# A change to a kernel

A Trainium2 kernel in raw Bass. Each change is traced through the code before it is run; then its result is given, and at the end why.

## The inputs

From the reference program:

~~~python
D_MODEL = 2048
BATCH = 1
SEQ = 256
DEPTH = 1
F32 = jnp.float32
CHUNK = 64
N_META = 16
N_MIXERS = 3
CONV_WIDTH = 31
MLA_HEADS = D_MODEL // 128
MLA_Q_LORA = D_MODEL // 4
MLA_KV_LORA = D_MODEL // 8
MLA_NOPE = 128
MLA_ROPE = 64
MLA_V = 128
ROPE_THETA = 10000.0
Q_BLOCK = 128
HGRN_HEAD_DIM = 128
HGRN_HEADS = D_MODEL // HGRN_HEAD_DIM
HGRN_BLOCK = 16
N_EXPERTS = 32
N_GROUPS = 4
EXPERTS_PER_GROUP = N_EXPERTS // N_GROUPS
TOP_K = 2
EXPERT_FF = D_MODEL // 4
MOE_BLOCK = 256
DEEPNORM_ALPHA = (2 * DEPTH) ** 0.25
DEEPNORM_BETA = (8 * DEPTH) ** -0.25
N_CONV_LAYERS = len(range(0, DEPTH, N_MIXERS))
N_MLA_LAYERS = len(range(1, DEPTH, N_MIXERS))
N_HGRN_LAYERS = len(range(2, DEPTH, N_MIXERS))
LN_EPS = 1e-5
RMS_EPS = 1e-6
kernel_name = 'hybrid_chunk_causal_conv_mla_hgrn2_moe'
~~~

The reference program's inputs, by name, type and shape:

~~~text
x: float32 [1, 256, 2048]
meta_tokens: float32 [16, 2048]
ln_mix_g: float32 [1, 2048]
ln_mix_b: float32 [1, 2048]
ln_ffn_g: float32 [1, 2048]
ln_ffn_b: float32 [1, 2048]
conv_pw1_w: float32 [1, 2048, 4096]
conv_pw1_b: float32 [1, 4096]
conv_dw_w: float32 [1, 31, 2048]
conv_dw_b: float32 [1, 2048]
conv_ln_g: float32 [1, 2048]
conv_ln_b: float32 [1, 2048]
conv_pw2_w: float32 [1, 2048, 2048]
conv_pw2_b: float32 [1, 2048]
mla_wdq: float32 [0, 2048, 512]
mla_q_norm_g: float32 [0, 512]
mla_wuq: float32 [0, 512, 3072]
mla_wdkv: float32 [0, 2048, 320]
mla_kv_norm_g: float32 [0, 256]
mla_wukv: float32 [0, 256, 4096]
mla_wo: float32 [0, 2048, 2048]
hgrn_w_in: float32 [0, 2048, 8192]
hgrn_lb_logits: float32 [1, 2048]
hgrn_norm_g: float32 [0, 128]
hgrn_wo: float32 [0, 2048, 2048]
router_w: float32 [2048, 32]
router_b: float32 [32]
moe_w_gate: float32 [1, 32, 2048, 512]
moe_w_up: float32 [1, 32, 2048, 512]
moe_w_down: float32 [1, 32, 512, 2048]
~~~

## The kernel

This version passes the check below. Parts that the changes do not touch are left out, as marked.

~~~python
import concourse.bass as bass
from concourse import mybir
from concourse.bass import ds
from contextlib import ExitStack
D = 2048
SEQ = 256
META = 16
LEN = META + SEQ
TAPS = 31
E = 32
GROUPS = 4
PER = E // GROUPS
FF = 512
P = 128
KT = D // P
TT = SEQ // P
SLOTS = 64
BLOCKS = SEQ // SLOTS
ALPHA = 2.0 ** 0.25
LN_EPS = 1e-5
PAD = TAPS - 1 - META
PAR = 5 + TAPS
RING = 12
RAW = 4
PARTS = 4
W1_CHUNKS = 2 * KT
W_CHUNKS = W1_CHUNKS + KT
QUAD = 4
QUADS = E // QUAD
# ... lines 30 to 32 left out
BEGUN = 2
SUMMED = 4
# ... lines 35 to 40 stand in the diff
SHIFT_TILES = KT - 2
SHIFTED = ((0, 4), (4, 8), (8, 12), (12, 14))
SQUARED = ((0, 4), (4, 8), (14, 15), (8, 12), (12, 14), (15, 16))
NORMED = ((0, 1), (1, 2), (2, 4), (4, 8), (8, 12), (12, 16))
def build(nc, xT_in, x_in, par_in, w1, w2, b2, ln1_g, ln1_b, ln2_g, ln2_b, rw_in, rb_in, wg, wu, wd, out):
    f32, bf16, u32, i32 = mybir.dt.float32, mybir.dt.bfloat16, mybir.dt.uint32, mybir.dt.int32
    f32r = mybir.dt.float32r
    ALU, ACT, AX = mybir.AluOpType, mybir.ActivationFunctionType, mybir.AxisListType
    ctx = ExitStack()
    with ctx:
        def sb(name, shape, dt=f32):
            return ctx.enter_context(nc.sbuf_tensor(name, shape, dt))
        def sem(name):
            return ctx.enter_context(nc.semaphore(name))
# ... lines 55 to 66 left out
        hT = xT[:, :, 0:SEQ]
        s_lo = under("s_lo", [P, KT, SEQ])
        conv = sb("conv", [P, KT, SEQ])
        x_hi = under("x_hi", [P, KT, LEN])
# ... lines 71 to 78 stand in the diff
        terms_r = under("terms_r", [P, TERMS, SEQ])
        terms = sb("terms", [P, TERMS, SEQ])
# ... lines 81 to 83 left out
        ones = sb("ones", [P, P])
        mean_w = sb("mean_w", [P, P])
        ident = sb("ident", [P, P])
# ... lines 87 to 90 left out
        before = sb("before", [P, P], bf16)
        ones_b = sb("ones_b", [P, P], bf16)
        rw = sb("rw", [P, KT * E])
        logit_parts = glu_sig[:, 0, 0:SEQ]
        norm_tmp = glu_sig[:, 1, 0:TT]
        rb = sb("rb", [P, E])
        stats = sb("stats", [P, TT, 4, 6])
        mv = sb("mv", [P, TT, 2])
        rstd = sb("rstd", [P, TT])
# ... lines 100 to 114 stand in the diff
        picked = sb("picked", [P, E])
        routed = sb("routed", [P, TT, E], bf16)
        rank = sb("rank", [P, TT, E])
        weight = sb("weight", [P, TT, E])
# ... lines 119 to 123 left out
        slot_no = sb("slot_no", [P, BLOCKS, SLOTS])
        pick = sb("pick", [P, TT, QUAD, SLOTS], f32r)
# ... lines 126 to 137 stand in the diff
        wd_end = wd.rearrange("e (f p) n -> e p f n", p=P)
        ps = ctx.enter_context(nc.psum_tensor("ps", [P, 8, 512], f32))
        def running(j):
            bank = 7 - j % 2
# ... lines 142 to 151 stand in the diff
        arrived_odd = sem("arrived_odd")
        first_used = sem("first_used")
        freed = [sem(f"freed{s}") for s in range(RING)]
        xT_in_s = [sem("xT_lo"), sem("xT_hi")]
        par_s, x_s, b2_s, gain_s, bias_s, rw_s, rb_s = (
            sem(n) for n in ("par_in", "x_in", "b2_in", "gain_in", "bias_in", "rw_in", "rb_in"))
# ... lines 158 to 162 left out
        w_used = sem("w_used")
        primed = sem("primed")
# ... lines 165 to 174 left out
        shift_ps, shifted = sem("shift_ps"), sem("shifted")
        centred = sem("centred")
        squared = sem("squared")
        var_in = sem("var_in")
# ... lines 179 to 181 left out
        pool_steps = sem("pool_steps")
        scaled = sem("scaled")
# ... lines 184 to 193 stand in the diff
        logit_sum = sem("logit_sum")
        scores_s = sem("scores")
# ... lines 196 to 199 left out
        weighted = sem("weighted")
# ... lines 201 to 203 left out
        x_sb = sem("x_sb")
# ... lines 205 to 215 left out
        total_0 = sem("total_0")
# ... lines 217 to 220 left out
        def wait(eng, s, value):
            if isinstance(value, int) and value <= 0:
                return
            eng.wait_ge(s, value)
# ... lines 225 to 277 left out
        def _(sp):
# ... lines 279 to 289 left out
            def pw2_chunk(k):
                n = W1_CHUNKS + k
                low_made(sp, n - RAW)
                sp.dma_start(ring[:, raw_slot(n), :], w2[k * P:(k + 1) * P, :]).then_inc(arrived[raw_slot(n)], 16)
# ... lines 294 to 299 stand in the diff
            for part in range(2):
                sp.dma_start(b2_rows[part:part + 1, :].bitcast(f32).rearrange("o (p k) -> o p k", k=KT),
                             b2_parts[:, part, :].bitcast(f32)).then_inc(b2_rows_s, 16)
            for k in range(RAW):
# ... lines 304 to 317 stand in the diff
                        for c in (2 * a, 2 * a + 1):
# ... lines 319 to 325 left out
                    src = w_v[ds(e, 1), a, :, :].rearrange("o p n -> (o p) n")
                    if (kind, a) == ("gate", 0) and in_advance(n):
                        continue
                    if (kind, a) == ("gate", 0) and not n_is_first(n):
                        odd = q % 2
                        sp.wait_ge(first_used, n)
# ... lines 332 to 335 left out
                    if in_halves(n) and kind != "down":
                        for half in range(2):
                            if (a, half) == (0, 1):
                                sp.wait_ge(first_used, n + 1)
# ... lines 340 to 382 left out
        def _(pool):
# ... lines 384 to 429 left out
            def shift_tiles(a, b):
                pool.wait_ge(kept, b)
                pool.wait_ge(shifted, 1)
                part = conv[:, a:b, :]
                nc.gpsimd.tensor_tensor(part, part, shift.rearrange("p (o t) -> p o t", o=1)
                                        .broadcast_to([P, b - a, SEQ]), ALU.subtract).then_inc(centred, 1)
            def inverse_root(count, dst, var):
                pool.wait_ge(var_ready, count)
                nc.gpsimd.tensor_tensor(dst, var, minus_half[:, 0:dst.shape[1]], ALU.pow).then_inc(root_made, 1)
# ... lines 439 to 449 left out
            for n in range(W1_CHUNKS + 2, W_CHUNKS):
# ... lines 451 to 462 stand in the diff
                cols = slice(c * 512, (c + 1) * 512)
                pool.wait_ge(scaled_r, c + 1)
                nc.gpsimd.tensor_tensor(result[:, 1, cols], result[:, 1, cols], bias[:, cols], ALU.add
                                        ).then_inc(out_pool, 1)
        @block.scalar
        def _(act):
            def preload(func):
                act.preload_act_table(func)
            def high(n, c):
                act.wait_ge(arrived[raw_slot(c)], 16 * (n - c) // RAW + 16 * (c // RAW) + 16)
                wait(act, w_used, n - PARTS + 1)
# ... lines 474 to 476 left out
            for half in range(2):
                high(half, half)
                act.wait_ge(xT_in_s[half], 16)
# ... lines 480 to 484 left out
            def gates_of(i):
                for j in range(4):
                    tile = 4 * i + j
                    last = isinstance(tile, int) and tile == KT - 1
                    at = tile * PAR
# ... lines 490 to 535 left out
            for c, (a, b) in enumerate(SQUARED):
# ... lines 537 to 540 left out
                nc.scalar.activation(squares[:, a:b, :], conv[:, a:b, :], ACT.Square).then_inc(squared, 1)
# ... lines 542 to 544 left out
            act.wait_ge(var_in, 1)
            nc.scalar.activation(rstd_c, var_c, ACT.Sqrt).then_inc(root, 1)
            preload(ACT.Silu)
            for k in range(KT):
# ... lines 549 to 551 left out
                nc.scalar.activation(conv[:, k, :], conv[:, k, :], ACT.Silu,
                                     scale=par[:, k * PAR + 3:k * PAR + 4],
# ... lines 554 to 580 stand in the diff
                    chunk_used(act, UP_END, n + 1)
                    wait(act, mid_done, n)
                    nc.scalar.activation(act_sb, ps_gu[:, q % 2 * 256:q % 2 * 256 + 256], ACT.Silu).then_inc(act_done, 1)
                    if q == QUAD - 1 and ends:
                        break
                    if q == QUAD - 1:
                        copy_x(i + 1)
                    chunk_used(act, DOWN_END, n + 1)
                    wait(act, add_ps, 8 * (2 * i + q // 2))
# ... lines 590 to 595 stand in the diff
            late = load_late(act)
# ... lines 597 to 624 left out
        def _(dve):
            n_step, n_root = [0], [0]
            def done(ins):
                n_step[0] += 1
                ins.then_inc(step, 1)
                dve.wait_ge(step, n_step[0])
# ... lines 631 to 662 left out
            def conv_tile(tile):
# ... lines 664 to 680 left out
                nc.vector.tensor_tensor(rest, sums_ab[0], rest, ALU.add).then_inc(taps, 1)
                dve.wait_ge(taps, count + DVE_TAPS + 1)
                if tile == KT - 1:
                    nc.vector.tensor_tensor(conv[:, tile, :], sums_ab[1], rest, ALU.add).then_inc(taps, 1)
                    return
                nc.vector.tensor_tensor(sums_ab[1], sums_ab[1], rest, ALU.add).then_inc(taps, 1)
                dve.wait_ge(taps, count + DVE_TAPS + 2)
                if tile >= SHIFT_TILES:
                    dve.wait_ge(shifted, 1)
                    nc.vector.tensor_tensor(conv[:, tile, :], sums_ab[1], shift, ALU.subtract).then_inc(taps, 1)
                elif tile == 0:
                    nc.vector.tensor_copy(total_c, sums_ab[1]).then_inc(taps, 1)
                else:
                    nc.vector.tensor_tensor(total_c, sums_ab[1], total_c, ALU.add).then_inc(taps, 1)
            make_u(0)
            for tile in range(KT):
                conv_tile(tile)
                if tile == 4:
# ... lines 699 to 704 stand in the diff
                a, b = NORMED[c]
                dve.wait_ge(centred, 4)
                part = conv[:, a:b, :]
                done(nc.vector.tensor_tensor(part, part, over_tiles(mean_sb, a, b), ALU.subtract))
            def scale_tiles(c):
                a, b = NORMED[c]
                part = conv[:, a:b, :]
                nc.vector.tensor_tensor(part, part, over_tiles(rstd_c, a, b), ALU.mult).then_inc(scaled, 1)
            def split_tiles(c):
                a, b = NORMED[c]
                dve.wait_ge(silu_c, b)
                nc.vector.tensor_copy(s_hi[:, a:b, :], conv[:, a:b, :]).then_inc(s_hi_s, 1)
                dve.wait_ge(s_hi_s, c + 1)
                nc.vector.tensor_tensor(s_lo[:, a:b, :], conv[:, a:b, :], s_hi[:, a:b, :].bitcast(f32),
                                        ALU.subtract).then_inc(s_lo_s, 1)
            dve.wait_ge(sums, 1)
            done(nc.vector.tensor_copy(mean_sb, ps_mean))
            done(nc.vector.tensor_tensor(newton, ps_mean, mean_sb, ALU.mult))
# ... lines 723 to 728 stand in the diff
            done(nc.vector.reciprocal(rstd_c, rstd_c))
# ... lines 730 to 733 left out
            for c in range(2, len(NORMED)):
                centre_tiles(c)
# ... lines 736 to 807 stand in the diff
                    sel[:, t, :].rearrange("p (g e) -> p g e", g=GROUPS),
                    gmark[:, t, :].rearrange("p (g o) -> p g o", o=1).broadcast_to([P, GROUPS, PER]), ALU.add)
            done(ins)
# ... lines 811 to 831 stand in the diff
                    pick[:, :, :, :],
                    slot_no[:, ds(block_of(QUAD * i), 1), :].rearrange("p (o i) s -> p o i s", o=1)
# ... lines 834 to 840 stand in the diff
                ins = nc.vector.tensor_scalar(more[:, b:b + 1], most[:, :], float(b * SLOTS), float(QUADS),
                                              ALU.is_gt, ALU.mult)
            done(ins)
            done(nc.vector.reduce_sum(quads_f[:, 0:1], more[:, :], AX.X))
            done(nc.vector.tensor_scalar(quads_f[:, 1:2], quads_f[:, 0:1], -1.0, None, ALU.add))
            done(nc.vector.tensor_scalar(quads_f[:, 2:3], quads_f[:, 0:1], 16.0, -24.0, ALU.mult, ALU.add))
# ... lines 847 to 852 stand in the diff
                                                   scale=1.0, scalar=0.0, op0=ALU.mult, op1=ALU.add,
                                                   accum_out=gates[:, k, t:t + 1]).then_inc(step, 1)
                    n_step[0] += 1
                    dve.wait_ge(step, n_step[0])
            done(nc.vector.tensor_tensor(gsum[:, :], gates[:, 0, :], gates[:, 1, :], ALU.add))
            done(nc.vector.reciprocal(gsum[:, :], gsum[:, :]))
            for k in range(2):
                ins = nc.vector.tensor_tensor(gates[:, k, :], gates[:, k, :], gsum[:, :], ALU.mult)
# ... lines 861 to 866 left out
            def add_rows(adds, banks):
                for k in banks:
                    dve.wait_ge(add_ps, adds + k + 1)
                    part = h[:, k // 4, k % 4 * 512:(k % 4 + 1) * 512]
                    nc.vector.tensor_tensor(part, part, ps_add[:, k % 2, :], ALU.add).then_inc(added, 1)
            def quad(i, ends=False, adds=None):
# ... lines 873 to 875 left out
                wait(dve, pT_ps, 2 * i)
                nc.vector.tensor_tensor(
                    pick_w[:, :, :, :], pick[:, :, :, :].bitcast(f32),
                    weight[:, :, ds(expert_of(QUAD * i), QUAD)].rearrange("p t (i o) -> p t i o", o=1)
                    .broadcast_to([P, TT, QUAD, SLOTS]), ALU.mult).then_inc(weighted, 1)
# ... lines 881 to 890 stand in the diff
                    combines = q % 2 == 0 and not (q == 0 and isinstance(i, int))
                    dve.wait_ge(act_done, n + 1)
                    wait(dve, midT_ps, n)
                    up = 256 - q % 2 * 256
                    nc.vector.tensor_tensor(mid, act_sb, ps_gu[:, up:up + 256], ALU.mult).then_inc(mid_done, 1)
# ... lines 896 to 902 left out
                    if q % 2 == 1:
                        dve.wait_ge(pT_ps, pair + 1)
                        wait(dve, add_ps, 8 * pair)
                        nc.vector.tensor_copy(pickT[:, :, :], ps_pT.rearrange("p (t c) -> p t c", t=TT)
# ... lines 907 to 912 stand in the diff
                                          ps_y[SLOTS:P, :, :].rearrange("p b n -> p (b n)")).then_inc(y_sb[1], 1)
# ... lines 914 to 932 left out
            def end_add(c):
                cols = slice(c * 512, (c + 1) * 512)
# ... lines 935 to 983 left out
        def _(pe):
# ... lines 985 to 1026 left out
            def squares_part(c):
                pe.wait_ge(squared, c + 1)
                for k in range(*SQUARED[c]):
                    mm = nc.tensor.matmul(ps_var, mean_w[:, :], squares[:, k, :], start=(k == 0),
# ... lines 1031 to 1039 left out
            nc.tensor.matmul(ps_shift, mean_w[:, :], total_c, start=True, stop=True).then_inc(shift_ps, 1)
            pe.wait_ge(b2_rows_s, 32)
# ... lines 1042 to 1047 stand in the diff
            for bank in range(2):
                prime_x(bank)
            pe.wait_ge(shifted, 1)
# ... lines 1051 to 1055 left out
            squares_part(5).then_inc(sums, 1)
            prime_x(3)
# ... lines 1058 to 1064 stand in the diff
            mm.then_inc(primed, 1)
            def pw2_part(t, k):
# ... lines 1067 to 1070 left out
                for at, (part, nb) in enumerate(order):
# ... lines 1072 to 1076 left out
                    mm = nc.tensor.matmul(ps[:, 4 * t + nb, :], s_part[:, k, t * P:(t + 1) * P],
                                          ring_r[:, slot, nb * 512:(nb + 1) * 512],
                                          start=False, stop=(k == KT - 1 and part == 2))
                    if k == KT - 1 and part == 2 and at < len(order) - (1 if t == 1 else 0):
                        mm.then_inc(pw2, 1)
                return mm
            for step_k in range(KT + PW2_LEAD):
# ... lines 1084 to 1088 left out
                if step_k >= PW2_LEAD:
                    k = step_k - PW2_LEAD
# ... lines 1091 to 1119 stand in the diff
            nc.tensor.matmul(ps[:, 2, E:2 * E], before[:, :], routed[:, 1, :], start=False, stop=True)
            nc.tensor.matmul(ps[:, 3, 0:E], ones_b[:, :], routed[:, 0, :], start=True, stop=False)
            nc.tensor.matmul(ps[:, 3, 0:E], ones_b[:, :], routed[:, 1, :], start=False, stop=True
                             ).then_inc(ranks_ps, 1)
            def gather(i, banks):
                pe.wait_ge(picked_s, i + 1)
                for b in banks:
                    wait(pe, x_sb, 8 * i + b - 1)
                    for kk in range(2):
                        for at, (part, t) in enumerate(((h_hi, 0), (h_hi, 1), (h_lo, 0), (h_lo, 1))):
                            mm = nc.tensor.matmul(ps_x[:, b % 2, kk * 256:(kk + 1) * 256],
                                                  part[:, t, 2 * b + kk, :],
# ... lines 1132 to 1137 stand in the diff
                pe.wait_ge(y_sb[0], rows)
                pe.wait_ge(y_sb[1], rows)
                pe.wait_ge(pT_sb, pairs)
                for k in banks:
                    t, cb = k // 4, k % 4
                    wait(pe, added, adds + max(k - 1, 0))
# ... lines 1144 to 1149 left out
            def end_down(c, n):
# ... lines 1151 to 1158 left out
                for f in range(4):
                    for g in range(2):
                        mm = nc.tensor.matmul(ps_y[g * SLOTS:(g + 1) * SLOTS, c % 2, 0:256],
# ... lines 1162 to 1173 left out
            def quad(i, ends=False, adds=None):
                if adds is None:
                    adds = 16 * i - 8 if not ends else last_adds
                for q in range(QUAD):
# ... lines 1178 to 1184 left out
                    for m in range(4):
# ... lines 1186 to 1201 left out
                        if q == 0:
                            pe.wait_ge(x_sb, 8 * i + 2 * m + 2)
                        for c in range(4):
                            for hh in range(2):
                                mm = nc.tensor.matmul(
# ... lines 1207 to 1210 left out
                        if m == 1:
                            mm.then_inc(first_used, 1)
# ... lines 1213 to 1219 stand in the diff
                        pe.wait_ge(weighted, i + 1)
                        wait(pe, pT_sb, pair)
                        for t in range(TT):
                            mm = nc.tensor.transpose(ps_pT[:, t * P:(t + 1) * P],
                                                     pick_w[:, t, q - 1:q + 1, :].rearrange("p i s -> p (i s)"),
                                                     ident[:, :])
                        mm.then_inc(pT_ps, 1)
# ... lines 1227 to 1229 left out
                    wait(pe, midT_sb, n)
                    for c in range(2):
                        src = mid[:, c * P:(c + 1) * P] if ends and q == QUAD - 1 else mid[:, c::2]
                        mm = nc.tensor.transpose(ps_mid[:, c * P:(c + 1) * P], src, ident[:, :])
                    mm.then_inc(midT_ps, 1)
# ... lines 1235 to 1247 left out
                    wait(pe, y_sb[0], n)
                    wait(pe, y_sb[1], n)
                    for f in range(4):
                        s = 8 + f
                        landed(8 + f // 2 * 2, n)
                        for nb in range(2):
                            for g in range(2):
                                mm = nc.tensor.matmul(ps_y[g * SLOTS:(g + 1) * SLOTS, nb, :],
                                                      midT[:, f % 2, (f // 2) * SLOTS:(f // 2 + 1) * SLOTS],
                                                      ring[:, s, g * 1024 + nb * 512:g * 1024 + (nb + 1) * 512],
# ... lines 1258 to 1266 stand in the diff
            late = load_late(pe)
            late_adds = load_late_adds(pe)
# ... lines 1269 to 1278 left out
def kernel(**inputs):
# ... lines 1280 to 1289 left out
    rw = inp["router_w"].reshape(KT, P, E).transpose(1, 0, 2).reshape(P, KT * E)
# ... lines 1291 to 1304 left out
~~~

## The check

Each version is built for the chip and then run in the instruction-level simulator with its race detector on. The run must end, and the outputs must be finite and agree with the reference within bounds. A version can fail by a data race, a semaphore race, a deadlock, NaN or inf, wrong values, a read of memory that it has not written, or a refusal by the build. The simulator fills memory that was never written with NaN and refuses most reads of bytes that still belong to an earlier tile. The race detector takes semaphore waits and drains, with what follows from them, as order. Queue order serves between TensorE's matmuls and transposes, except in the row-tile case below; on another engine it does not order a compute instruction's write after an earlier compute instruction's read, whatever the distance. It also counts as data races, when nothing orders them, two engines on one PSUM bank and 32-partition quadrant, reads included; two matmuls from different row tiles of one tiling mode into one bank and quadrant; and two Pool instructions in which different Q7 cores both read or both write the same 16 partitions, the cores being counted from each operand's start partition. A wait on an engine's compute instruction covers its earlier compute instructions. Most reads of SBUF or PSUM bytes last written under another tensor's name are refused, padding included.

## Change 1, to the kernel above

~~~diff
--- before.py
+++ after.py
@@ -35,6 +35,7 @@
 DVE_TAPS = TAPS - BEGUN - SUMMED
 AHEAD = 8
 WARM = 22
+AFTER_LOGITS = 12
 TERMS = 17
 PAIR_OF = (0, 1, 2, 1)
 TILE_OPS = DVE_TAPS + 3
@@ -71,8 +72,12 @@
         h = sb("h", [P, TT, D])
         gain_bias_r = under("gain_bias_r", [P, 2, D])
         b2_rows = gain_bias_r[0:2, 1, :]
-        gain_bias = sb("gain_bias", [P, 2, D])
-        gain, bias = gain_bias[:, 0, :], gain_bias[:, 1, :]
+        h_lo_all = sb("h_lo_all", [P, 2, D])
+        gain, bias = (conv[:, 8 * a:8 * a + 8, :].rearrange("p k t -> p (k t)") for a in range(2))
+        gain_cols, bias_cols = sb("gain_cols", [P, KT]), sb("bias_cols", [P, KT])
+        gain_k, bias_k = sb("gain_k", [P, KT]), sb("bias_k", [P, KT])
+        row_sums = sb("row_sums", [P, 2, E])
+        offset = sb("offset", [P, TT, E])
         par = sb("par", [P, KT * PAR])
         glu_sig = sb("glu_sig", [P, 2, LEN])
         u = sb("u", [P, 2, PAD + LEN])
@@ -100,15 +105,11 @@
         score = sb("score", [P, TT, E])
         sel = sb("sel", [P, TT, E])
         top8 = sb("top8", [P, TT, GROUPS, 8])
-        gscore = sb("gscore", [P, TT, GROUPS])
         gbest = sb("gbest", [P, TT])
-        gmark = sb("gmark", [P, TT, GROUPS])
-        gfirst = sb("gfirst", [P, TT])
         grank = sb("grank", [P, GROUPS])
         sel_in = sb("sel_in", [P, TT, E])
         best = sb("best", [P, TT, 8])
         best_at = sb("best_at", [P, TT, 8], u32)
-        best_f = sb("best_f", [P, TT, 2])
         hot = sb("hot", [P, 2, TT, E])
         gates = sb("gates", [P, 2, TT])
         gsum = sb("gsum", [P, TT])
@@ -126,12 +127,13 @@
         pick_w = sb("pick_w", [P, TT, QUAD, SLOTS])
         pickT = sb("pickT", [P, TT, P])
         h_hi = terms_r[:, 0:16, :].rearrange("p (t b) (a n) -> p t (b a) n", t=TT, a=2)
-        h_lo = s_lo[:, :, :].rearrange("p (t b) (a n) -> p t (b a) n", t=TT, a=2)
+        h_lo = gain_bias_r[:, :, :].rearrange("p t (k n) -> p t k n", n=P)
         def by_k(t, g):
             return h[:, t, g * 1024:(g + 1) * 1024].rearrange("p (n c) -> p c n", c=8)
-        xgT = gain_bias[:, :, :].rearrange("p a (k i s) -> p (a k) i s", i=QUAD, s=SLOTS)
+        xgT = conv[:, :, :].rearrange("p k (i s) -> p k i s", i=QUAD)
         y_all = sb("y", [P, D])
         y = y_all[:, :]
+        bias_rw = pick_w[:, :, :, :].rearrange("p t i s -> p (t i s)")
         act_sb, mid = u[:, 0, 0:256], u[:, 1, 0:256]
         midT = par[:, 0:256].rearrange("p (c s) -> p c s", c=2)
         result = ring[:, 0:TT, :]
@@ -142,10 +144,20 @@
             return ps[:, bank, 0:SEQ], ps[:, bank, SEQ:2 * SEQ]
         def products_of(j):
             return terms[:, SUMMED * (j % 2):SUMMED * (j % 2) + SUMMED, :]
+        ps_sums = ps[:, 5, SEQ:SEQ + 2 * E]
+        ps_raw = ps[:, 6, 0:TT * E].rearrange("p (t e) -> p t e", t=TT)
+        ps_score, ps_hot, ps_rank0 = (ps[:, 7, a * TT * E:(a + 1) * TT * E].rearrange("p (t e) -> p t e", t=TT)
+                                      for a in range(3))
+        small = 3 * TT * E
+        gscore, gmark = (ps[:, 7, small + a * TT * GROUPS:small + (a + 1) * TT * GROUPS]
+                         .rearrange("p (t g) -> p t g", t=TT) for a in range(2))
+        gfirst = ps[:, 7, small + 2 * TT * GROUPS:small + 2 * TT * GROUPS + TT]
+        best_f = ps[:, 7, small + 32:small + 32 + 2 * TT].rearrange("p (t k) -> p t k", t=TT)
         ps_shift, ps_mean, ps_var = ps[:, 5, 0:SEQ], ps[:, 5, 0:SEQ], ps[:, 4, 0:SEQ]
         ps_end = ps[:, 4:6, :]
         ps_gain = ps[:, 0:3, :]
         SCALED_BANK = (6, 7, 3, 4)
+        ROWS_BANK = (6, 4)
         ps_gu, ps_mid, ps_pT = ps[:, 0, :], ps[:, 1, 0:256], ps[:, 1, 256:512]
         ps_y, ps_x, ps_add = ps[:, 2:4, :], ps[:, 4:6, :], ps[:, 6:8, :]
         arrived = [sem(f"arrived{s}") for s in range(RING)]
@@ -184,10 +196,14 @@
         silu_c = sem("silu_c")
         pw2 = sem("pw2")
         step = sem("step")
-        h_ready = sem("h_ready")
+        cols_s = sem("cols_in")
+        rows_sum_in, sums_ps, sums_sb = sem("rows_sum_in"), sem("sums_ps"), sem("sums_sb")
+        raw_sb = sem("raw_sb")
+        rows_ps = sem("rows_ps")
+        normed = sem("normed")
         hT_ps = sem("hT_ps")
         hT_sb = sem("hT_sb")
-        h_hi_0, h_lo_0, h_split_1 = sem("h_hi_0"), sem("h_lo_0"), sem("h_split_1")
+        h_hi_s, h_lo_s = sem("h_hi"), sem("h_lo")
         logits_T = sem("logits_T")
         logits = sem("logits")
         logit_sb = sem("logit_sb")
@@ -294,6 +310,13 @@
             xT_v = xT_in.rearrange("(k p) t -> p k t", p=P)
             pw1_chunks(0, xT_v)
             sp.dma_start(b2_cols[:, :], b2.rearrange("o (p k) -> (o p) k", k=KT)).then_inc(b2_s, 16)
+            sp.dma_start(rw[:, :], rw_in).then_inc(rw_s, 16)
+            sp.dma_start(rb[:, :], rb_in.broadcast_to([P, E])).then_inc(rb_s, 16)
+            for dst, src in ((gain_cols, ln1_g), (bias_cols, ln1_b)):
+                sp.dma_start(dst[:, :], src.rearrange("o (k p) -> p (o k)", p=P)).then_inc(cols_s, 16)
+            for dst, src in ((gain_k, ln1_g), (bias_k, ln1_b)):
+                sp.dma_start(dst[:, :].rearrange("p (g c) -> p g c", g=2),
+                             src.rearrange("o (g p c) -> p (o g) c", g=2, c=8)).then_inc(cols_s, 16)
             with sp.Fori(1, KT // 4) as i:
                 pw1_chunks(i)
             sp.wait_ge(b2_lo, 1)
@@ -304,14 +327,8 @@
                 pw2_chunk(k)
             sp.wait_ge(w_used, W1_CHUNKS)
             sp.dma_start(h[:, :, :], x_in.rearrange("(t p) d -> p t d", p=P)).then_inc(x_s, 16)
-            sp.dma_start(gain, ln1_g.broadcast_to([P, D])).then_inc(gain_s, 16)
-            sp.dma_start(rw[:, :], rw_in).then_inc(rw_s, 16)
-            sp.dma_start(rb[:, :], rb_in.broadcast_to([P, E])).then_inc(rb_s, 16)
             for k in range(RAW, KT):
                 pw2_chunk(k)
-                if k == RAW + 3:
-                    sp.wait_ge(primed, 1)
-                    sp.dma_start(bias, ln1_b.broadcast_to([P, D])).then_inc(bias_s, 16)
             def expert_chunks(n, e, q, ends=False):
                 for kind, a, s in LOADS:
                     if ends and kind == "down":
@@ -451,12 +468,13 @@
                 low(n, n % 4)
             for t in range(TT):
                 inverse_root(1 + t, rstd[:, t:t + 1], mv[:, t, 1:2])
-            pool.wait_ge(h_hi_0, 2)
-            pool.wait_ge(w_used, W_CHUNKS)
-            for g in range(2):
+            pool.wait_ge(primed, 1)
+            for n in range(4):
+                t, g = n % 2, n // 2
                 part = slice(8 * g, 8 * g + 8)
-                nc.gpsimd.tensor_tensor(h_lo[:, 0, part, :], by_k(0, g), h_hi[:, 0, part, :].bitcast(f32),
-                                        ALU.subtract).then_inc(h_lo_0, 1)
+                pool.wait_ge(h_hi_s, n + 1)
+                nc.gpsimd.tensor_tensor(h_lo[:, t, part, :], by_k(t, g), h_hi[:, t, part, :].bitcast(f32),
+                                        ALU.subtract).then_inc(h_lo_s, 1)
             inverse_root(1 + TT, rstd[:, :], mv[:, :, 1])
             pool.wait_ge(bias2_s, 16)
             for c in range(4):
@@ -554,27 +572,42 @@
                                      bias=par[:, k * PAR + 4:k * PAR + 5]).then_inc(silu_c, 1)
             for n in range(W1_CHUNKS + PARTS + 1, W_CHUNKS):
                 high(n, n)
+            preload(ACT.Sigmoid)
+            for n in range(4 * TT):
+                if n < 7:
+                    act.wait_ge(pw2, n + 1)
+                else:
+                    act.wait_ge(w_used, W_CHUNKS)
+                nc.scalar.activation(h[:, n // 4, n % 4 * 512:(n % 4 + 1) * 512], ps[:, n, :], ACT.Copy
+                                     ).then_inc(raw_sb, 1)
             for n in range(4):
                 t, half = n // 2, n % 2
-                if n == 2:
-                    for g in range(2):
-                        nc.scalar.activation(h_hi[:, 0, 8 * g:8 * g + 8, :], by_k(0, g), ACT.Copy).then_inc(h_hi_0, 1)
-                    act.wait_ge(logits, 1)
-                    nc.scalar.activation(logit_parts[:, 0:P], ps[:, 0, 0:P], ACT.Copy).then_inc(logit_sb, 1)
                 act.wait_ge(hT_ps, n + 1)
                 nc.scalar.activation(hT[:, 8 * half:8 * half + 8, t * P:(t + 1) * P],
                                      ps[:, 4 * t + 2 * half:4 * t + 2 * half + 2, :]
                                      .rearrange("p b (k c) -> p (b k) c", c=P), ACT.Copy).then_inc(hT_sb, 1)
-            preload(ACT.Sigmoid)
+            act.wait_ge(logits, 1)
+            nc.scalar.activation(logit_parts[:, 0:P], ps[:, 0, 0:P], ACT.Copy).then_inc(logit_sb, 1)
+            def high_rows(n):
+                t, g = n % 2, n // 2
+                act.wait_ge(normed, t + 1)
+                nc.scalar.activation(h_hi[:, t, 8 * g:8 * g + 8, :], by_k(t, g), ACT.Copy).then_inc(h_hi_s, 1)
+            high_rows(0)
             act.wait_ge(logit_sum, 1)
-            nc.scalar.activation(score[:, :, :], score[:, :, :], ACT.Sigmoid).then_inc(scores_s, 1)
+            nc.scalar.activation(ps_score, ps_raw, ACT.Sigmoid).then_inc(scores_s, 1)
+            nc.scalar.activation(score[:, :, :], ps_raw, ACT.Sigmoid).then_inc(scores_s, 1)
+            for n in range(1, 4):
+                high_rows(n)
             preload(ACT.Silu)
             def copy_x(i):
                 chunk_used(act, UP_END, QUAD * i)
                 for b in range(8):
                     act.wait_ge(x_ps, 8 * i + b + 1)
-                    nc.scalar.activation(xgT[:, 2 * b:2 * b + 2, :, :], ps_x[:, b % 2, :].rearrange(
-                        "p (k i s) -> p k i s", k=2, s=SLOTS), ACT.Copy).then_inc(x_sb, 1)
+                    for k in (2 * b, 2 * b + 1):
+                        ins = nc.scalar.activation(xgT[:, k, :, :].rearrange("p i s -> p (i s)"),
+                                                   ps_x[:, b % 2, k % 2 * 256:(k % 2 + 1) * 256], ACT.Identity,
+                                                   scale=gain_k[:, k:k + 1], bias=bias_k[:, k:k + 1])
+                    ins.then_inc(x_sb, 1)
             def quad(i, ends=False):
                 for q in range(QUAD):
                     n = QUAD * i + q
@@ -590,6 +623,7 @@
                     half = slice(q % 2 * SLOTS, (q % 2 + 1) * SLOTS)
                     nc.scalar.activation(y[half, 0:1024], ps_y[0:SLOTS, :, :].rearrange("p b n -> p (b n)"), ACT.Copy
                                          ).then_inc(y_sb[0], 1)
+            act.wait_ge(cols_s, 64)
             copy_x(0)
             quad(0)
             quads = load_quads(act)
@@ -699,6 +733,12 @@
                     dve.wait_ge(b2_hi, 1)
                     nc.vector.tensor_tensor(b2_parts[:, 1, :], b2_cols[:, :], b2_parts[:, 0, :].bitcast(f32),
                                             ALU.subtract).then_inc(b2_lo, 1)
+                    dve.wait_ge(rw_s, 16)
+                    dve.wait_ge(cols_s, 64)
+                    rw_k = rw[:, :].rearrange("p (k e) -> p k e", e=E)
+                    for cols, dst in ((bias_cols, bias_rw.rearrange("p (k e) -> p k e", e=E)), (gain_cols, rw_k)):
+                        nc.vector.tensor_tensor(dst, rw_k, cols[:, :].rearrange("p (k o) -> p k o", o=1)
+                                                .broadcast_to([P, KT, E]), ALU.mult).then_inc(rows_sum_in, 1)
             def over_tiles(row, a, b):
                 return row.rearrange("p (o t) -> p o t", o=1).broadcast_to([P, b - a, SEQ])
             def centre_tiles(c):
@@ -723,6 +763,8 @@
             dve.wait_ge(sums, 2)
             nc.vector.scalar_tensor_tensor(out=var_c, in0=ps_var, scalar=LN_EPS, in1=newton,
                                            op0=ALU.add, op1=ALU.subtract).then_inc(var_in, 1)
+            dve.wait_ge(sums_ps, 1)
+            nc.vector.tensor_copy(row_sums[:, :, :].rearrange("p a e -> p (a e)"), ps_sums).then_inc(sums_sb, 1)
             for c in range(2):
                 centre_tiles(c)
             dve.wait_ge(root, 1)
@@ -736,72 +778,57 @@
                 scale_tiles(c)
                 split_tiles(c - 1)
             split_tiles(len(NORMED) - 1)
-            def norm_stats(t, src, bank_done):
+            def norm_stats(t):
                 for c in range(4):
-                    bank_done(c)
-                    ins = nc.vector.bn_stats(stats[:, t, c, :], src[:, c])
+                    dve.wait_ge(raw_sb, 4 * t + c + 1)
+                    ins = nc.vector.bn_stats(stats[:, t, c, :], h[:, t, c * 512:(c + 1) * 512])
                 done(ins)
                 done(nc.vector.bn_aggr(mv[:, t, :], stats[:, t, :, :].rearrange("p c s -> p (c s)")))
                 nc.vector.tensor_scalar(mv[:, t, 1:2], mv[:, t, 1:2], LN_EPS, None, ALU.add).then_inc(var_ready, 1)
+            def logit_offset(t):
                 inverse_root(rstd[:, t:t + 1], mv[:, t, 1:2], norm_tmp)
-            def norm_apply(t, ready, src, scaled_by_gain, dst):
-                first = []
-                for c in range(5):
-                    if c < 4:
-                        nc.vector.scalar_tensor_tensor(out=scaled_by_gain[:, c, :], in0=src[:, c, :],
-                                                       scalar=mv[:, t, 0:1], in1=gain[:, c * 512:(c + 1) * 512],
-                                                       op0=ALU.subtract, op1=ALU.mult).then_inc(step, 1)
-                        n_step[0] += 1
-                        first.append(n_step[0])
-                    if c > 0:
-                        cols = slice((c - 1) * 512, c * 512)
-                        dve.wait_ge(step, first[c - 1])
-                        nc.vector.scalar_tensor_tensor(out=dst[:, cols], in0=scaled_by_gain[:, c - 1, :],
-                                                       scalar=rstd[:, t:t + 1], in1=bias[:, cols],
-                                                       op0=ALU.mult, op1=ALU.add).then_inc(ready, 1)
-            dve.wait_ge(gain_s, 16)
-            dve.wait_ge(bias_s, 16)
-            for t in range(TT):
-                def bank_done(c):
-                    if 4 * t + c < 7:
-                        dve.wait_ge(pw2, 4 * t + c + 1)
-                    else:
-                        dve.wait_ge(w_used, W_CHUNKS)
-                norm_stats(t, ps[:, 4 * t:4 * t + 4, :], bank_done)
-                banks = ps[:, 4 * t:4 * t + 4, :]
-                norm_apply(t, h_ready, banks, banks, h[:, t, :])
-            dve.wait_ge(h_ready, 4 * TT)
-            for g in range(2):
-                nc.vector.tensor_copy(h_hi[:, 1, 8 * g:8 * g + 8, :], by_k(1, g)).then_inc(h_split_1, 1)
-            for g in range(2):
-                part = slice(8 * g, 8 * g + 8)
-                dve.wait_ge(h_split_1, g + 1)
-                nc.vector.tensor_tensor(h_lo[:, 1, part, :], by_k(1, g), h_hi[:, 1, part, :].bitcast(f32), ALU.subtract
-                                        ).then_inc(h_split_1, 1)
+                done(nc.vector.tensor_scalar(offset[:, t, :], row_sums[:, 1, :], mv[:, t, 0:1], rstd[:, t:t + 1],
+                                             ALU.mult, ALU.mult))
+                done(nc.vector.tensor_tensor(offset[:, t, :], row_sums[:, 0, :], offset[:, t, :], ALU.subtract))
+            def normalise(t):
+                dve.wait_ge(hT_ps, 2 + 2 * t)
+                nc.vector.tensor_scalar(h[:, t, :], h[:, t, :], mv[:, t, 0:1], rstd[:, t:t + 1],
+                                        ALU.subtract, ALU.mult).then_inc(normed, 1)
+            dve.wait_ge(sums_sb, 1)
+            norm_stats(0)
+            logit_offset(0)
+            norm_stats(1)
+            normalise(0)
+            logit_offset(1)
+            normalise(1)
             dve.wait_ge(logits, 2)
             nc.vector.tensor_copy(logit_parts[:, P:2 * P], ps[:, 1, 0:P]).then_inc(logit_sb, 1)
             dve.wait_ge(logits_T, 1)
-            nc.vector.tensor_reduce(score[:, :, :], ps[:, 2, 0:SEQ].rearrange("p (t g e) -> p t e g", t=TT, g=4),
-                                    AX.X, ALU.add).then_inc(logit_sum, 1)
+            done(nc.vector.tensor_reduce(ps_raw, ps[:, 2, 0:SEQ].rearrange("p (t g e) -> p t e g", t=TT, g=4),
+                                         AX.X, ALU.add))
+            for t in range(TT):
+                ins = nc.vector.scalar_tensor_tensor(out=ps_raw[:, t, :], in0=ps_raw[:, t, :], scalar=rstd[:, t:t + 1],
+                                                     in1=offset[:, t, :], op0=ALU.mult, op1=ALU.add)
+            ins.then_inc(logit_sum, 1)
             dve.wait_ge(consts, N_CONSTS)
             dve.wait_ge(rb_s, 16)
             dve.wait_ge(scores_s, 1)
             rb_b = rb[:, :].rearrange("p (o e) -> p o e", o=1).broadcast_to([P, TT, E])
-            done(nc.vector.tensor_tensor(sel[:, :, :], score[:, :, :], rb_b, ALU.add))
+            done(nc.vector.tensor_tensor(sel[:, :, :], ps_score, rb_b, ALU.add))
             for t in range(TT):
                 for g in range(GROUPS):
                     ins = nc.vector.max(top8[:, t, g, :], sel[:, t, g * PER:(g + 1) * PER])
             done(ins)
-            done(nc.vector.tensor_tensor(gscore[:, :, :], top8[:, :, :, 0], top8[:, :, :, 1], ALU.add))
-            done(nc.vector.tensor_reduce(gbest[:, :], gscore[:, :, :], AX.X, ALU.max))
+            done(nc.vector.tensor_reduce(gscore, top8[:, :, :, 0:2], AX.X, ALU.add))
+            done(nc.vector.tensor_reduce(gbest[:, :], gscore, AX.X, ALU.max))
             gb = gbest[:, :].rearrange("p (t o) -> p t o", o=1).broadcast_to([P, TT, GROUPS])
             gr = grank[:, :].rearrange("p (o g) -> p o g", o=1).broadcast_to([P, TT, GROUPS])
-            done(nc.vector.tensor_tensor(gmark[:, :, :], gscore[:, :, :], gb, ALU.is_equal))
-            done(nc.vector.tensor_tensor(gmark[:, :, :], gmark[:, :, :], gr, ALU.mult))
-            done(nc.vector.tensor_reduce(gfirst[:, :], gmark[:, :, :], AX.X, ALU.max))
-            gf = gfirst[:, :].rearrange("p (t o) -> p t o", o=1).broadcast_to([P, TT, GROUPS])
-            done(nc.vector.tensor_tensor(gmark[:, :, :], gr, gf, ALU.is_equal))
-            done(nc.vector.tensor_scalar(gmark[:, :, :], gmark[:, :, :], -1.0, 1e30, ALU.add, ALU.mult))
+            done(nc.vector.tensor_tensor(gmark, gscore, gb, ALU.is_equal))
+            done(nc.vector.tensor_tensor(gmark, gmark, gr, ALU.mult))
+            done(nc.vector.tensor_reduce(gfirst, gmark, AX.X, ALU.max))
+            gf = gfirst.rearrange("p (t o) -> p t o", o=1).broadcast_to([P, TT, GROUPS])
+            done(nc.vector.tensor_tensor(gmark, gr, gf, ALU.is_equal))
+            done(nc.vector.tensor_scalar(gmark, gmark, -1.0, 1e30, ALU.add, ALU.mult))
             for t in range(TT):
                 ins = nc.vector.tensor_tensor(
                     sel_in[:, t, :].rearrange("p (g e) -> p g e", g=GROUPS),
@@ -811,21 +838,21 @@
             for t in range(TT):
                 done(nc.vector.max(best[:, t, :], sel_in[:, t, :]))
                 done(nc.vector.max_index(best_at[:, t, :], best[:, t, :], sel_in[:, t, :]))
-            done(nc.vector.tensor_copy(best_f[:, :, :], best_at[:, :, 0:2]))
+            done(nc.vector.tensor_copy(best_f, best_at[:, :, 0:2]))
             no_b = expert_no[:, :].rearrange("p (o e) -> p o e", o=1).broadcast_to([P, TT, E])
             for k in range(2):
-                ins = nc.vector.tensor_tensor(hot[:, k, :, :], no_b,
+                ins = nc.vector.tensor_tensor((ps_hot, hot[:, 1, :, :])[k], no_b,
                                               best_f[:, :, k:k + 1].broadcast_to([P, TT, E]), ALU.is_equal)
             done(ins)
-            nc.vector.tensor_tensor(routed[:, :, :], hot[:, 0, :, :], hot[:, 1, :, :], ALU.add
+            nc.vector.tensor_tensor(routed[:, :, :], ps_hot, hot[:, 1, :, :], ALU.add
                                     ).then_inc(routed_s, 1)
             dve.wait_ge(routed_s, 1)
             dve.wait_ge(ranks_ps, 1)
             ps_rank = ps[:, 2, 0:TT * E].rearrange("p (t e) -> p t e", t=TT)
-            done(nc.vector.scalar_tensor_tensor(out=rank[:, :, :], in0=ps_rank, scalar=1.0,
+            done(nc.vector.scalar_tensor_tensor(out=ps_rank0, in0=ps_rank, scalar=1.0,
                                                 in1=routed[:, :, :], op0=ALU.add, op1=ALU.mult))
-            done(nc.vector.tensor_scalar(rank[:, :, :], rank[:, :, :], -1.0, None, ALU.add))
-            def pick_slots(i):
+            done(nc.vector.tensor_scalar(ps_rank0, ps_rank0, -1.0, None, ALU.add))
+            def pick_slots(i, rank=rank):
                 wait(dve, x_ps, 8 * i)
                 wait(dve, weighted, i)
                 nc.vector.tensor_tensor(
@@ -834,7 +861,9 @@
                     .broadcast_to([P, TT, QUAD, SLOTS]),
                     rank[:, :, ds(expert_of(QUAD * i), QUAD)].rearrange("p t (i o) -> p t i o", o=1)
                     .broadcast_to([P, TT, QUAD, SLOTS]), ALU.is_equal).then_inc(picked_s, 1)
-            pick_slots(0)
+            pick_slots(0, rank=ps_rank0)
+            done(nc.vector.tensor_copy(rank[:, :, :], ps_rank0))
+            done(nc.vector.tensor_copy(hot[:, 0, :, :], ps_hot))
             done(nc.vector.reduce_max(most[:, :], ps[:, 3, 0:E], AX.X))
             nc.vector.memset(more[:, 0:1], float(QUADS))
             for b in range(1, BLOCKS):
@@ -847,6 +876,7 @@
             done(nc.vector.tensor_scalar(quads_f[:, 3:4], quads_f[:, 0:1], float(MID_QUAD - QUADS), None, ALU.add))
             done(nc.vector.tensor_scalar(quads_f[:, 4:5], quads_f[:, 3:4], 16.0, -8.0, ALU.mult, ALU.add))
             nc.vector.tensor_copy(quads_i[:, :], quads_f[:, :]).then_inc(pairs_s, 1)
+            dve.wait_ge(scores_s, 2)
             for k in range(2):
                 for t in range(TT):
                     nc.vector.tensor_tensor_reduce(out=picked[:, :], in0=score[:, t, :], in1=hot[:, k, t, :],
@@ -881,10 +911,7 @@
                 if not ends:
                     pick_slots(i + 1)
                 if isinstance(i, int):
-                    dve.wait_ge(h_lo_0, 2)
-                    dve.wait_ge(h_split_1, 4)
-                    nc.vector.tensor_scalar(h[:, :, :], h[:, :, :], ALPHA, None, ALU.mult).then_inc(total_0, 1)
-                    dve.wait_ge(total_0, 1)
+                    dve.wait_ge(h_lo_s, 4)
                 for q in range(QUAD):
                     n = QUAD * i + q
                     pair = 2 * i + q // 2
@@ -907,6 +934,17 @@
                                               ).then_inc(pT_sb, 1)
                     if q == QUAD - 1 and ends:
                         break
+                    if isinstance(i, int) and q < 2:
+                        dve.wait_ge(rows_ps, q + 1)
+                        part = h[:, :, q * 1024:(q + 1) * 1024]
+                        gain_1, bias_1 = (ps[:, bank:bank + 2, :].rearrange("p (o b) n -> p o (b n)", o=1)
+                                          .broadcast_to([P, TT, 1024]) for bank in ROWS_BANK)
+                        nc.vector.scalar_tensor_tensor(out=part, in0=part, scalar=ALPHA, in1=gain_1,
+                                                       op0=ALU.mult, op1=ALU.mult).then_inc(total_0, 1)
+                        dve.wait_ge(total_0, 2 * q + 1)
+                        nc.vector.scalar_tensor_tensor(out=part, in0=bias_1, scalar=ALPHA, in1=part,
+                                                       op0=ALU.mult, op1=ALU.add).then_inc(total_0, 1)
+                        dve.wait_ge(total_0, 2 * q + 2)
                     chunk_used(dve, DOWN_END, n + 1)
                     wait(dve, add_ps, 8 * pair)
                     nc.vector.tensor_copy(y[q % 2 * SLOTS:(q % 2 + 1) * SLOTS, 1024:2048],
@@ -1042,6 +1080,12 @@
             pe.wait_ge(made, KT)
             for bank in range(4):
                 prime_bias(bank)
+            pe.wait_ge(rows_sum_in, 2)
+            for a, part in enumerate((bias_rw, rw[:, :])):
+                for k in range(KT):
+                    mm = nc.tensor.matmul(ps_sums[:, a * E:(a + 1) * E], ones[:, :], part[:, k * E:(k + 1) * E],
+                                          start=(k == 0), stop=(k == KT - 1))
+            mm.then_inc(sums_ps, 1)
             for c in range(2):
                 squares_part(c)
             pe.wait_ge(x_s, 16)
@@ -1058,7 +1102,7 @@
             for bank in (6, 7):
                 prime_bias(bank)
                 prime_x(bank)
-            pe.wait_ge(var_in, 1)
+            pe.wait_ge(sums_sb, 1)
             for bank in (4, 5):
                 prime_bias(bank)
                 mm = prime_x(bank)
@@ -1091,29 +1135,28 @@
                     pw2_part(1, k).then_inc(w_used, 1)
             def keep_clock(count):
                 for _ in range(count):
-                    mm = nc.tensor.matmul(ps[:, 3, :], ident[:, :], h[:, 0, 0:512], start=True, stop=True)
+                    mm = nc.tensor.matmul(ps[:, 3, 0:P], ones[:, :], ones[:, :], start=True, stop=True)
                 return mm
-            pe.wait_ge(rw_s, 16)
             for t in range(TT):
                 for k in range(KT):
                     if k % 4 == 0:
-                        pe.wait_ge(h_ready, 4 * t + k // 4 + 1)
+                        pe.wait_ge(raw_sb, 4 * t + k // 4 + 1)
                     mm = nc.tensor.transpose(ps[:, 4 * t + k // 4, (k % 4) * P:(k % 4 + 1) * P],
                                              h[:, t, k * P:(k + 1) * P], ident[:, :])
                     if k % 8 == 7:
                         mm.then_inc(hT_ps, 1)
+            for t in range(TT):
                 pe.wait_ge(hT_sb, 2 + 2 * t)
                 for k in range(KT):
                     cg = k % 4
                     mm = nc.tensor.matmul(ps[cg * E:(cg + 1) * E, t, 0:P], rw[:, k * E:(k + 1) * E],
                                           hT[:, k, t * P:(t + 1) * P], start=(k < 4), stop=(k >= KT - 4))
                 mm.then_inc(logits, 1)
+            for t in range(TT):
                 pe.wait_ge(logit_sb, t + 1)
                 mm = nc.tensor.transpose(ps[:, 2, t * P:(t + 1) * P], logit_parts[:, t * P:(t + 1) * P], ident[:, :])
-                if t == 0:
-                    keep_clock(4)
             mm.then_inc(logits_T, 1)
-            keep_clock(4).then_inc(first_used, 1)
+            keep_clock(AFTER_LOGITS).then_inc(first_used, 1)
             pe.wait_ge(routed_s, 1)
             nc.tensor.matmul(ps[:, 2, 0:E], before[:, :], routed[:, 0, :], start=True, stop=True)
             nc.tensor.matmul(ps[:, 2, E:2 * E], ones_b[:, :], routed[:, 0, :], start=True, stop=False)
@@ -1132,6 +1175,15 @@
                                                   pick[:, t, :, :].rearrange("p i s -> p (i s)"),
                                                   start=(at == 0), stop=(at == 3))
                     mm.then_inc(x_ps, 1)
+            def rows_part(half):
+                wait(pe, total_0, 2 * half)
+                for bank, cols in zip(ROWS_BANK, (gain_cols, bias_cols)):
+                    for k in range(8):
+                        at = 8 * half + k
+                        mm = nc.tensor.matmul(ps[:, bank + k // 4, k % 4 * P:(k % 4 + 1) * P],
+                                              cols[:, at:at + 1].broadcast_to([P, P]), ident[:, :],
+                                              start=True, stop=True)
+                mm.then_inc(rows_ps, 1)
             def landed(s, n):
                 pe.wait_ge(arrived[s], 16 * (landed_before(s) + n) + 16)
             def combine(rows, pairs, adds, banks):
@@ -1213,7 +1265,16 @@
                         elif half == 1 or n_is_first(n):
                             mm.then_inc(freed[s + 2], 1)
                         if n_is_first(n) and m < 2:
+                            if m == 0:
+                                pe.wait_ge(h_lo_s, 4)
                             gather(0, range(4 + 2 * m, 6 + 2 * m))
+                    if isinstance(i, int) and q < 2:
+                        if q == 0:
+                            pe.wait_ge(x_sb, 8)
+                            pe.wait_ge(weighted, 1)
+                        rows_part(q)
+                    if isinstance(i, int) and q == 2:
+                        pe.wait_ge(total_0, 4)
                     if combines:
                         combine(n, pair, (adds, 16 * i)[q // 2], range(0, 4))
                     if q % 2 == 1:
@@ -1258,9 +1319,7 @@
                                                       start=(f == 0), stop=(f == 3))
                         if f % 2 == 1:
                             mm.then_inc(freed[s], 1)
-            pe.wait_ge(h_hi_0, 2)
-            pe.wait_ge(h_split_1, 4)
-            pe.wait_ge(h_lo_0, 2)
+            pe.wait_ge(h_lo_s, 2)
             gather(0, range(0, 4))
             quad(0)
             quads = load_quads(pe)
~~~

### Trace

1. Hunks in the diff's order.
- Constants: `AFTER_LOGITS = 12`.
- SBUF names: `gain_bias` goes and `h_lo_all` stands over `gain_bias_r`. `gain`, `bias` and `xgT` become views of `conv`. New: `gain_cols`, `bias_cols`, `gain_k`, `bias_k`, `row_sums`, `offset`.
- Small router tensors go. `h_lo` moves to `gain_bias_r`, and `bias_rw` is a view of `pick_w`.
- PSUM: `ps_sums` in bank 5 columns 256 to 319, `ps_raw` in bank 6, router scratch in bank 7, `ROWS_BANK = (6, 4)`.
- Semaphores: `cols_s`, `rows_sum_in`, `sums_ps`, `sums_sb`, `raw_sb`, `rows_ps`, `normed`, `h_hi_s`, `h_lo_s`.
- SP: `rw`, `rb` and four column loads come early; the broadcast gain and bias loads go.
- Pool: four `h_lo` pieces.
- ACT: raw copies of eight banks, `hT`, `high_rows`, two sigmoids, scaled `copy_x`.
- DVE: the products `bias_rw` and `rw` at tile 4, the `row_sums` copy, statistics from `h`, logit offsets, router operands in PSUM, and the residual rebuilt from `rows_ps`.
- PE: the `ps_sums` matmuls, transposes of raw rows, `rows_part`, new waits.

2. The column loads. `cols_s` receives four increments of 16, which is 64. Both DVE and ACT wait for `cols_s` at 64, the full total, so a partial count cannot pass. `rw_s` receives 16 and DVE waits 16. For the view `"(g p c) -> p (o g) c"` with g=2 and c=8, column d = g*1024 + p*8 + c, the layout of `by_k`, which splits its columns as (n c) and gives `[p, c, n]`. The shapes agree, 2 by 8 into KT=16.

3. The products at tile 4. The lines are `for cols, dst in ((bias_cols, bias_rw...), (gain_cols, rw_k)):` and `nc.vector.tensor_tensor(dst, rw_k, ...).then_inc(rows_sum_in, 1)`. Trip one reads `rw` (512 fp32 per partition) and writes `bias_rw`. Trip two reads `rw` and writes `rw` over the same 2048 bytes. Is the write of trip two ordered after the read of trip one? The body of the loop holds only the instruction; nothing calls `done`, and no `dve.wait_ge(rows_sum_in, 1)` stands between the trips. The waits on `rw_s` and `cols_s` stand before the loop. Both instructions are on VectorE, and the check says that queue order there does not order a write after an earlier read, whatever the distance.

4. Could another edge supply that order? The two instructions are neighbours and no wait on any semaphore is issued between them. The only consumer of `rows_sum_in` shown is `pe.wait_ge(rows_sum_in, 2)`, which follows both. The Trainium skill's VectorE page describes a pipeline drain after each op but calls it a start-to-start gap rather than a fence, and it asks for semaphores for same-engine read-after-write; it gives no order that the detector would count here. The second trip's in-place use of `rw` is element by element within one instruction and is no fault. The write against the previous instruction's read stays unordered.

5. Does the surrounding code treat such pairs as needing a wait? The removed `norm_apply` waits `dve.wait_ge(step, first[c - 1])`, the loop over `picked` waits `step` after each trip, and `mid` waits `midT_ps` before being rewritten. These lines are consistent with the rule as stated.

6. `ps_sums` in bank 5. PE issues the `ps_shift` matmul into bank 5 with `shift_ps`, then waits `b2_rows_s` at 32 and `made` at KT, primes banks 0 to 3, waits `rows_sum_in` at 2, and writes columns 256 to 319 of bank 5. The reader of `ps_shift` announces itself with `shifted`, and `pe.wait_ge(shifted, 1)` comes later, after `prime_x(0)` and `prime_x(1)`. `rows_sum_in` comes from tile 4, long before `total_c` is complete at tile 13. Does `made` cover the reader? The lines that raise `made` and copy `shift` are left out, so this stays a possible second conflict in bank 5 and is not decided.

7. The other end of `ps_sums`. DVE waits `sums_ps`, copies bank 5, and raises `sums_sb`; PE waits `sums_sb` before `prime_bias(4)` and `prime_bias(5)`. The copy stands after the `var_in` instruction on DVE, so the replaced wait on `var_in` is covered too. DVE reads the bank only after `sums` at 1, when the mean matmuls are done. The two groups share has_written bits but each is complete before the next start clears them, so values survive.

8. `bias_rw` in `pick_w`. PE reads it before `sums_ps`; DVE waits `sums_ps` before any `pick_w` product, so that reuse is closed. `rw`'s read by PE comes after `rows_sum_in` at 2, also closed.

9. Raw copies. `raw_sb` rises to 8; PE transposes for t=0, k=0 wait 1, and for t=1, k=12 wait 8, so bank 4t+j is rewritten after its copy. `normalise(t)` waits `hT_ps` at 2 and 4, and the statistics are already covered by `done`. Over the bn_stats reads of `h`, that ordering holds.

10. `h_lo` counts. Pool makes t = n%2, g = n//2, so `h_lo_s` at 2 gives g=0 for both t, enough for banks 0 to 3 (tiles 0 to 7); the wait for 4 precedes banks 4 to 7. Pool writes `gain_bias_r` after `primed`, when `b2_rows` has been read by the priming matmuls.

11. Router scratch. `ps_raw` in bank 6 is read by ACT twice after `logit_sum`, and DVE's next accesses are in bank 7 after `scores_s` at 1, while ACT's second sigmoid reads bank 6: different banks. `score` in SBUF is read only after `scores_s` at 2. `rows_part(0)` writes banks 6, 7, 4 and 5 after `x_sb` at 8 and `weighted` at 1; the DVE copies of `ps_rank0` and `ps_hot` precede `weighted`. `total_0` guards the second half at 2 and the combine at 4.

12. Weighing. The first fault met is likely at tile 4: the gain product overwrites `rw` while nothing orders it after the bias product's read. The missing order needs no particular schedule. The bank 5 question of step 6 is only possible and would be of the same class. Values, counts and legality elsewhere trace well, so the forecast is that the race detector reports a data race on `rw`.

Verdict before the run: it fails with a data race (chance of passing: 10 in 100).

### Result

The version was refused by the build.

~~~text
ValueError: Your last dimension for in_ln1_g ap.ap=[[1, 128], [128, 16]] isn't contiguous! This results in O(n) DMAs for 1 element each. Fix or silence with `dma_start(..., allow_slow_non_contiguous=True)` or `with nc.allow_non_contiguous_dma(reason=...)`, which add [1, 1] padding
  line 1361, in kernel: build(nc, *args, out)
  line 293, in build: @block.sync
  line 316, in _: sp.dma_start(dst[:, :], src.rearrange("o (k p) -> p (o k)", p=P)).then_inc(cols_s, 16)
~~~

## Trying a fix

The message names `ap=[[1, 128], [128, 16]]` for `in_ln1_g`: partition p steps 1 and k steps P = 128 over KT = 16, so `"o (k p) -> p (o k)"` gives single-element runs. The change added this load; the same expression serves `ln1_b`. The `gain_k` and `bias_k` loads end in contiguous runs of 8. A repair can supply contiguous runs without silencing the refusal. Giving partition p the features p * 16 + k does so, as for `b2_cols`. Router weights, raw-row transposes and `rows_part` must follow that order: each transpose takes every 16th column, hence waits for the whole row block, and `rows_part` writes every 16th column. Step 3's unordered overwrite of `rw` gets a wait between trips; for step 6's undecided bank 5 question, PE waits for `shifted` before `ps_sums`.

~~~diff
--- before.py
+++ after.py
@@ -314,5 +314,5 @@
             sp.dma_start(rb[:, :], rb_in.broadcast_to([P, E])).then_inc(rb_s, 16)
             for dst, src in ((gain_cols, ln1_g), (bias_cols, ln1_b)):
-                sp.dma_start(dst[:, :], src.rearrange("o (k p) -> p (o k)", p=P)).then_inc(cols_s, 16)
+                sp.dma_start(dst[:, :], src.rearrange("o (p k) -> (o p) k", k=KT)).then_inc(cols_s, 16)
             for dst, src in ((gain_k, ln1_g), (bias_k, ln1_b)):
                 sp.dma_start(dst[:, :].rearrange("p (g c) -> p g c", g=2),
@@ -737,5 +737,7 @@
                     dve.wait_ge(cols_s, 64)
                     rw_k = rw[:, :].rearrange("p (k e) -> p k e", e=E)
-                    for cols, dst in ((bias_cols, bias_rw.rearrange("p (k e) -> p k e", e=E)), (gain_cols, rw_k)):
+                    for at, (cols, dst) in enumerate(((bias_cols, bias_rw.rearrange("p (k e) -> p k e", e=E)),
+                                                      (gain_cols, rw_k))):
+                        wait(dve, rows_sum_in, at)
                         nc.vector.tensor_tensor(dst, rw_k, cols[:, :].rearrange("p (k o) -> p k o", o=1)
                                                 .broadcast_to([P, KT, E]), ALU.mult).then_inc(rows_sum_in, 1)
@@ -1081,4 +1083,5 @@
             for bank in range(4):
                 prime_bias(bank)
+            pe.wait_ge(shifted, 1)
             pe.wait_ge(rows_sum_in, 2)
             for a, part in enumerate((bias_rw, rw[:, :])):
@@ -1140,8 +1143,8 @@
             for t in range(TT):
                 for k in range(KT):
-                    if k % 4 == 0:
-                        pe.wait_ge(raw_sb, 4 * t + k // 4 + 1)
+                    if k == 0:
+                        pe.wait_ge(raw_sb, 4 * t + 4)
                     mm = nc.tensor.transpose(ps[:, 4 * t + k // 4, (k % 4) * P:(k % 4 + 1) * P],
-                                             h[:, t, k * P:(k + 1) * P], ident[:, :])
+                                             h[:, t, k::KT], ident[:, :])
                     if k % 8 == 7:
                         mm.then_inc(hT_ps, 1)
@@ -1179,9 +1182,10 @@
                 wait(pe, total_0, 2 * half)
                 for bank, cols in zip(ROWS_BANK, (gain_cols, bias_cols)):
-                    for k in range(8):
-                        at = 8 * half + k
-                        mm = nc.tensor.matmul(ps[:, bank + k // 4, k % 4 * P:(k % 4 + 1) * P],
-                                              cols[:, at:at + 1].broadcast_to([P, P]), ident[:, :],
-                                              start=True, stop=True)
+                    for b in range(2):
+                        first = 64 * half + 32 * b
+                        for k in range(KT):
+                            mm = nc.tensor.matmul(ps[:, bank + b, k::KT],
+                                                  cols[:, k:k + 1].broadcast_to([P, P]),
+                                                  ident[:, first:first + 32], start=True, stop=True)
                 mm.then_inc(rows_ps, 1)
             def landed(s, n):
@@ -1347,5 +1351,5 @@
     tiles += [tap.reshape(KT, P) for tap in inp["conv_dw_w"][0]]
     par = np.stack(tiles, axis=0).transpose(2, 1, 0).reshape(P, KT * PAR)
-    rw = inp["router_w"].reshape(KT, P, E).transpose(1, 0, 2).reshape(P, KT * E)
+    rw = inp["router_w"].reshape(P, KT * E)
     arrays = {
         "xT": tokens.T, "x": inp["x"][0], "par": par, "w1": inp["conv_pw1_w"][0], "w2": inp["conv_pw2_w"][0],
~~~

Every column load now ends in a contiguous run: 16 elements for the first pair, 8 for the second. Host weights, products, transposes and logits share the order p * 16 + k; each `rows_part` bank receives 16 sets of 32 columns, all 512. The new waits name signals whose producers need nothing later on PE. Main risks are the strided transposes and outputs, and faults of this large change that the early refusal hid, so passing is about even. Chance of passing: 52 in 100.

The patched version failed with a semaphore race.

~~~text
SemaphoreRace: DVE (I-3072) increments semaphore 183:logit_sb from 1 to 2 and is not ordered after PE (I-5501)'s wait for it >= 1, which can be met by Activation (I-1514) (incremented it to 1) and also by this update: on hardware the wait may pass after either.
~~~

### A second try, on top of the first

The run shows the first cause was right: the build accepts the loads, and a fault that the refusal hid now shows. `logit_sb` has two producers: ACT copies bank 0 after `logits` reaches 1, DVE copies bank 1 after `logits` reaches 2. Formerly PE waited for `logit_sb` at 1 before the second logit matmuls, so DVE's increment was ordered after that wait. The change moved the wait into a third loop, behind both `logits` increments. DVE's copy can then finish before ACT's, satisfy the wait for 1 and let PE transpose columns of `logit_parts` that ACT has not written. The message's increment from 1 to 2 is DVE's. A repair can make PE wait for both, so both trips wait for TT = 2; no later increment of `logit_sb` is printed.

~~~diff
--- before.py
+++ after.py
@@ -1157,5 +1157,5 @@
                 mm.then_inc(logits, 1)
             for t in range(TT):
-                pe.wait_ge(logit_sb, t + 1)
+                pe.wait_ge(logit_sb, TT)
                 mm = nc.tensor.transpose(ps[:, 2, t * P:(t + 1) * P], logit_parts[:, t * P:(t + 1) * P], ident[:, :])
             mm.then_inc(logits_T, 1)
~~~

A wait for 2 can be met only by both copies, in either order, so no uncounted increment remains. Both copies depend only on `logits`, `hT_ps` and earlier work, all issued by PE before this wait, so no cycle arises. The other new counts have one incrementing engine or are waited on in full. What remains is the strided layout's values, the PSUM router scratch and the rebuilt residual, none of which this message proves. Chance of passing: 66 in 100.

The patched version passed the check.

The run confirms contiguous loads and a full `logit_sb` count, though the patched version was not run on a chip. The patch cures both faults and keeps the folded weights. It gives up the overlap of a row block's transposes with its raw copies. No run left out the wait on `shifted` alone. The first forecast's claim about producers guessed at the left-out lines that raise `shifted`.

## Why change 1 failed

In raw Bass, as here, the builder refuses a DMA whose last dimension is not contiguous, unless the code explicitly allows it. The Trainium skill's page on DMA bandwidth and descriptors says that such a dimension lowers to one descriptor per element and advises rearranging. Before the change, `gain` and `bias` were loaded as whole rows, broadcast over the partitions, so their runs were contiguous.

The second fault falls under the rule for a wait for at least a count. An increment that the wait did not count is safe when it is ordered after the wait, or after the increments that the wait counted. DVE's increment was ordered after neither. In the earlier kernel the t=1 logit matmuls followed the first wait on PE, and that protected it.

On a chip. The build refuses this version, so no program exists and nothing reaches a chip.

The trace in hindsight. Step 2 worked out the layout only for `"(g p c) -> p (o g) c"` and never formed the stride of `"o (k p) -> p (o k)"`, which the printed line gives.

By the check's stated rule the pair of steps 3 and 4 is unordered: the gain product's write to `rw` follows the bias product's read on VectorE with no wait between them. The build stopped the first version, and both later ones carry an added wait there. Step 12 is false in calling that race the first fault met and in forecasting a report from the race detector, since the build refused the version before any run. Its claim that counts and legality elsewhere trace well is false, since the refused load and the `logit_sb` count are both outside it.

Step 6 raised a fair question about bank 5 and rightly left it undecided. The patched version makes PE wait for `shifted` before the `ps_sums` matmuls, but no run had that wait missing once the build was passed, so a race there is not shown.

No step visited `pe.wait_ge(logit_sb, t + 1)`. Both ACT and DVE raise that semaphore, and step 1 passed over the loop that was split. The run after the first try reported the semaphore race.

To carry over. When a change adds a DMA through a `rearrange`, write out its [step, count] pairs and see whether the last step is 1. When it moves a wait, or the work that stood before or behind it, recheck which engines can meet each partial semaphore count.
